# A change to a kernel

A Trainium2 kernel in Tile for eight cores. Each change is traced through the code before it is run; then its result is given, and at the end why.

## The inputs

From the reference program:

~~~python
D_MODEL = 1024
BATCH = 1
SEQ = 1024
DEPTH = 1
N_META = 16
S5_WIDTH = D_MODEL // 2
S5_GROUP = 16
S5_GROUPS = S5_WIDTH // S5_GROUP
S5_STATE = 64
N_HEADS = D_MODEL // 128
HEAD_DIM = 64
V_DIM = 2 * HEAD_DIM
ATTN_WIDTH = N_HEADS * V_DIM
QK_WIDTH = N_HEADS * 2 * HEAD_DIM
REL_BUCKETS = 32
REL_MAX_DIST = 128
Q_BLOCK = 128
D_FF = 4 * D_MODEL
EPS = 1e-6
OFF_U = 0
OFF_Q = OFF_U + S5_WIDTH
OFF_K = OFF_Q + QK_WIDTH
OFF_V = OFF_K + QK_WIDTH
OFF_GS = OFF_V + ATTN_WIDTH
OFF_GA = OFF_GS + D_MODEL
IN_COLS = OFF_GA + D_MODEL
kernel_name = "hybrid_s5_diffattn_gated_encoder"
~~~

The reference program's inputs, by name, type and shape, before any split over the cores:

~~~text
x: bfloat16 [1, 1024, 1024]
meta_tokens: bfloat16 [16, 1024]
rel_bias_table: bfloat16 [32, 8]
norm_mix: bfloat16 [1, 1024]
w_in: bfloat16 [1, 1024, 5632]
s5_lambda_re: bfloat16 [1, 2, 32, 64]
s5_lambda_im: bfloat16 [1, 2, 32, 64]
s5_log_step: bfloat16 [1, 2, 32]
s5_b_re: bfloat16 [1, 2, 32, 64, 16]
s5_b_im: bfloat16 [1, 2, 32, 64, 16]
s5_c_re: bfloat16 [1, 2, 32, 16, 64]
s5_c_im: bfloat16 [1, 2, 32, 16, 64]
s5_d: bfloat16 [1, 512]
w_glu_a: bfloat16 [1, 512, 1024]
w_glu_b: bfloat16 [1, 512, 1024]
q_norm: bfloat16 [1, 64]
k_norm: bfloat16 [1, 64]
lambda_q1: bfloat16 [1, 64]
lambda_k1: bfloat16 [1, 64]
lambda_q2: bfloat16 [1, 64]
lambda_k2: bfloat16 [1, 64]
attn_subln: bfloat16 [1, 128]
w_attn_out: bfloat16 [1, 1024, 1024]
w_o: bfloat16 [1, 1024, 1024]
norm_ff: bfloat16 [1, 1024]
w_ff1: bfloat16 [1, 1024, 4096]
w_ff2: bfloat16 [1, 4096, 1024]
~~~

## The kernel

This version passes the check below. Parts that the changes do not touch are left out, as marked.

~~~python
import math
import numpy as np
import concourse.bass as bass
import concourse.tile as tile
from concourse import mybir
F32 = mybir.dt.float32
BF = mybir.dt.bfloat16
FH = mybir.dt.float16
AF = mybir.ActivationFunctionType
OP = mybir.AluOpType
AX = mybir.AxisListType
GR = [list(range(8))]
EPS = 1e-6
MAGIC = 12582912.0
NPOS = 1040
NCH = 130
NPW = 19
GC = 0.044715 * 1.5957691216057308
ALL = ("core_a", "core_b", "hbm")
def input_shard_spec():
    return {
        "s5_lambda_re": (None, None, ALL, None),
# ... lines 23 to 40 left out
def kernel(tc: tile.TileContext, ins: dict, outs: list) -> None:
    nc = tc.nc
    V, A, G, PE, SP = nc.vector, nc.scalar, nc.gpsimd, nc.tensor, nc.sync
# ... lines 44 to 52 left out
        ok = delta <= 1023
# ... lines 54 to 68 left out
    frow = nc.dram_tensor("frow_d", [2176], BF)
    pid = nc.partition_id()
    W = ins["w_in"][0].rearrange("(o p) c -> p o c", p=128)
    X = ins["x"][0]
    with tc.sbuf_pool(name="cst", bufs=1) as cst, \
            tc.sbuf_pool(name="ring", bufs=7) as ring, \
            tc.psum_pool(name="ps", bufs=2) as ps:
        def PT(shape, dt=F32):
            return ps.tile(shape, dt, name="tr", tag="tr")
        pmc = [0]
        def PM(shape, dt=F32, k=None):
            if k is None:
                k = pmc[0] % 2
                pmc[0] += 1
            return ps.tile(shape, dt, name="mm", tag="mm%d" % k, bufs=1)
        def PS(shape, dt=F32):
            return ps.tile(shape, dt, name="S", tag="S")
        ck = cst.tile([128, 384], FH, name="ck")
        idb = cst.tile([128, 128], BF, name="idb")
        idh = ck[:, 0:128]
        blk = ck[:, 128:256]
        one = ck[:, 256:384]
        nmix = cst.tile([128, 8], BF, name="nmix")
        nmixf = cst.tile([128, 8], F32, name="nmixf")
        nff = cst.tile([128, 8], BF, name="nff")
        nfff = cst.tile([128, 8], F32, name="nfff")
        hng = cst.tile([128, 8, 128], FH, name="hng")
        hnL = cst.tile([128, 8, 128], FH, name="hnL")
        epst = cst.tile([128, 1], F32, name="epst")
        xo = cst.tile([128, 1024], BF, name="xo")
        oT = hnL
        oR = cst.tile([128, 8, 128], FH, name="oR")
        yL = cst.tile([64, 8, 128], BF, name="yL")
        yR = cst.tile([64, 8, 128], BF, name="yR")
        yF = cst.tile([128, 4, 128], BF, name="yF")
        sg = cst.tile([128, 2, 8, 128], FH, name="sg")
        NB = 7
# ... lines 106 to 119 left out
        def load(j, pool=None, dep=None, tag=None):
            shp, src = loads[j]
            if pool is None:
                t = ring.tile(shp, BF, name="ws", tag="ws")
            elif tag:
                t = pool.tile(shp, BF, name=tag, tag=tag)
            else:
                t = pool.tile(shp, BF, name="w2_%d" % j)
            if dep is not None:
                G.tensor_copy(t[0:1, 0, 0:1], dep)
            q = shp[1] // 4
            for b in range(4):
                SP.dma_start(out=t[:, q * b:q * b + q], in_=src[:, q * b:q * b + q])
            chunks[j] = t
        p0c = tc.sbuf_pool(name="p0", bufs=1, side="right")
        p0 = p0c.__enter__()
        with tc.sbuf_pool(name="p1", bufs=1) as p1:
            wraw = p0.tile([128, 8, 448], BF, name="wraw")
            wq = p0.tile([128, 8, 448], FH, name="wq")
            mt = p0.tile([16, 1024], BF, name="mt")
            ohs = p0.tile([32, 17 * 128], FH, name="ohs")
            tab = p0.tile([32, 1], BF, name="tab")
            fc = p1.tile([128, 4 * NPW + NCH], F32, name="fc")
            par = p1.tile([128, 3, 4], BF, name="par")
            Bt = p1.tile([128, 2, 4, 16], BF, name="Bt")
            Ct = p1.tile([16, 2, 4, 128], BF, name="Ct", tag="ct")
            Dt = p1.tile([16, 4], BF, name="Dt")
            lq = p1.tile([128, 4, 64], BF, name="lq")
            gqk = p1.tile([128, 2], BF, name="gqk")
            gsub = p1.tile([128, 1], BF, name="gsub")
# ... lines 150 to 181 left out
            nc.scalar.preload_act_table_set("natural_log_exp_and_others")
            V.memset(epst[:], EPS)
            V.tensor_copy(idb[:], idh)
            V.tensor_copy(nmixf[:], nmix[:])
            hnX = [p0.tile([128, 8, 4, 128], FH, name="hnX%d" % h) for h in range(2)]
            hnM = p0.tile([128, 8, 16], FH, name="hnM")
            def norm(n, src, dst):
                ss = p0.tile([128, 1], F32, name="ss", tag="ss", bufs=2)
                rr = p0.tile([128, 1], F32, name="rr", tag="rr", bufs=2)
                jk = p0.tile([128, 1024], BF, name="junk", tag="junk")
                xr = p0.tile([128, 1024], FH, name="xr", tag="xr", bufs=2)
                A.activation(out=jk[:n], in_=src, func=AF.Square, accum_out=ss[:n])
                A.activation(out=rr[:n], in_=ss[:n], func=AF.Ln, scale=1.0 / 1024, bias=epst[:n])
                A.activation(out=rr[:n], in_=rr[:n], func=AF.Exp, scale=-0.5)
                V.tensor_scalar(xr[:n], src, rr[:n], None, OP.mult)
                for h in range(2):
                    pt = PT([128, 4, 128], FH)
                    for d in range(4):
                        PE.transpose(pt[:, d, 0:n], xr[:n, 512 * h + 128 * d:512 * h + 128 * d + 128], idh[:n, 0:n])
                    if h == 0:
                        V.tensor_copy(dst[:, 4 * h:4 * h + 4, 0:n], pt[:, :, 0:n])
                    else:
                        A.activation(out=dst[:, 4 * h:4 * h + 4, 0:n], in_=pt[:, :, 0:n], func=AF.Copy)
            def wfold(d, lo, hi, dve):
                if dve:
                    V.tensor_scalar(wq[:, d, lo:hi], wraw[:, d, lo:hi], nmixf[:, d:d + 1], None, OP.mult)
                else:
                    A.activation(out=wq[:, d, lo:hi], in_=wraw[:, d, lo:hi], func=AF.Copy, scale=nmixf[:, d:d + 1])
            def st(shape, dt=F32, nm=None, **kw):
                return p1.tile(shape, dt, name=nm, **kw)
            NT = NPW + NCH
# ... lines 213 to 247 left out
            qT = p1.tile([128, 1024], FH, name="qT")
            kT = p1.tile([128, NPOS], FH, name="kT")
            uT = p1.tile([128, 528], BF, name="uT")
            Ut = p1.tile([128, 4, NCH], BF, name="Ut")
            vu = p1.tile([128, 9, 192], BF, name="vu")
            gk1 = p1.tile([128, 1], F32, name="gk1")
            gq = p1.tile([128, 1], F32, name="gq")
            gsb = p1.tile([128, 1], F32, name="gsb")
            def half(pm, wlo, whi, h, c0=0):
                m = whi - wlo
                for c in range(c0, c0 + len(pm)):
                    for d in range(4):
                        PE.matmul(pm[c - c0][0:m, :], lhsT=wq[:, 4 * h + d, wlo:whi], rhs=hnX[h][:, 4 * c:4 * c + 4, d],
                                  start=(h == 0 and d == 0), stop=(h == 1 and d == 3))
            def rmsA(pm, n, onesm):
                sq = p0.tile([128, 512], BF, name="sq", tag="sq", bufs=4)
                A.activation(out=sq[:, 0:n], in_=pm[:, 0:n], func=AF.Square)
                return sq
            def rmsM(sq, n, onesm, pool):
                p2 = pool([128, 512])
                PE.matmul(p2[:, 0:n], lhsT=onesm, rhs=sq[:, 0:n], start=True, stop=True)
                return p2
            def rmsB(pm, p2, n, gain, out):
                rs = p0.tile([128, 512], F32, name="rs", tag="xr", bufs=2)
                A.activation(out=rs[:, 0:n], in_=p2[:, 0:n], func=AF.Ln, bias=epst[:])
                A.activation(out=rs[:, 0:n], in_=rs[:, 0:n], func=AF.Exp, scale=-0.5)
                V.scalar_tensor_tensor(out, pm[:, 0:n], gain[:], rs[:, 0:n], OP.mult, OP.mult)
            def rmsB2(pm, p2, gain, out):
                rs = [p0.tile([128, 512], F32, name="rs", tag="xr", bufs=2) for c in range(2)]
                for c in range(2):
                    A.activation(out=rs[c][:], in_=p2[c][:], func=AF.Ln, bias=epst[:])
                for c in range(2):
                    A.activation(out=rs[c][:], in_=rs[c][:], func=AF.Exp, scale=-0.5)
                    V.scalar_tensor_tensor(out[c], pm[c], gain[:], rs[c][:], OP.mult, OP.mult)
            def qrev(t, i):
                return qT[64 * t:64 * t + 64, 896 - 128 * i:1024 - 128 * i]
            def bias_rows():
                pf = PM([128, 512])
                for ch in range(17):
                    PE.matmul(pf[:, ch:ch + 1], lhsT=ohs[:, 128 * ch:128 * ch + 128], rhs=tab[:],
                              start=True, stop=True)
                fs = p1.tile([128, 17], BF, name="fs")
                V.tensor_copy(fs[:], pf[:, 0:17])
                SP.dma_start(out=bass.AP(frow, 0, [[17, 128], [1, 17]]), in_=fs[:])
# ... lines 292 to 300 left out
            Z = st([128, 2, 4, 16, 16], BF, nm="Z")
            WT = st([128, 2, 4, 128], BF, nm="WT")
# ... lines 303 to 314 left out
            SB = st([128, 2, 4, NCH], BF, nm="SB")
# ... lines 316 to 325 left out
            late = {}
            def s5_rt():
                late["Rt"] = st([128, 8, 112], FH, nm="Rt", tag="pg")
                G.memset(late["Rt"][:], 0.0)
                G.tensor_copy(late["Rt"][:, :, 48:64], idh.rearrange("p (t c) -> p t c", t=8))
            def s5_bc():
                V.tensor_tensor(pw[:, 0], mg[:], tri[:, 1, :, 0:NPW], OP.mult)
                V.tensor_tensor(pw[:, 1], mg[:], tri[:, 0, :, 0:NPW], OP.mult)
# ... lines 334 to 360 left out
                V.tensor_tensor(Bc[:, 1], b[2][:], b[3][:], OP.add)
            def bw(a, lo, n):
                return pw[:, a, :, lo:lo + n][:, :, :, None].to_broadcast([128, 4, n, 16])
            def bc(t, a, n):
                return t[:, a][:, :, None, :].to_broadcast([128, 4, n, 16])
            def s5_c():
                pc = PM([128, 2, 64], BF)
                for a in range(2):
                    for s in range(4):
                        PE.transpose(pc[:, a, 16 * s:16 * s + 16], Ct[:, a, s], idb[0:16, 0:16])
                pcv = pc[:].rearrange("p a (s c) -> p a s c", s=4)
                V.tensor_copy(Cs[:, 0], pcv[:, 0])
                V.tensor_scalar(Cs[:, 1], pcv[:, 1], -1.0, None, OP.mult)
            def s5_wi(a):
                x1, x2 = w1t[:, :, 0:8], w2t[:, :, 0:8]
                V.tensor_tensor(x1, bw(0, 9, 8), bc(Bc, a, 8), OP.mult)
                V.tensor_tensor(x2, bw(1, 9, 8), bc(Bc, 1 - a, 8), OP.mult)
                V.tensor_tensor(Wi[:, a], x1, x2, OP.subtract if a == 0 else OP.add)
            def s5_z():
                for a in range(2):
                    G.tensor_tensor(z1t[:], bw(0, 0, 9), bc(Cs, a, 9), OP.mult)
                    G.tensor_tensor(z2t[:], bw(1, 0, 9), bc(Cs, 1 - a, 9), OP.mult)
                    for dr in range(2):
                        zlo = 7 - 7 * dr
                        G.tensor_tensor(Z[:, a, 2 * dr:2 * dr + 2, zlo:zlo + 9], z1t[:, 2 * dr:2 * dr + 2],
                                        z2t[:, 2 * dr:2 * dr + 2], OP.add if a == 0 else OP.subtract)
                G.tensor_copy(r8v[:], r8[:, :, None].to_broadcast([128, 4, NCH]))
                G.memset(r8v[:, :, 0:1], 0.0)
            def s5_wt():
                for a in range(2):
                    pw_ = PT([128, 4, 128], BF)
                    for s in range(4):
                        PE.transpose(pw_[:, s], Wi[:, a, s].rearrange("p t c -> p (t c)"), idb[:])
                    A.activation(out=WT[:, a], in_=pw_[:], func=AF.Copy)
            def s5_h():
                ph = [PM([128, 512]) for _ in range(2)]
                for gp in range(2):
                    for g2 in range(2):
# ... lines 399 to 419 left out
            def s5_h3():
                Hs = late["Hs"]
                for t in range(8):
                    SP.dma_start(out=Tt[16 * t:16 * t + 16], in_=Hs[:, :, (7 - t) * 16:(7 - t) * 16 + 128])
            def s5_u():
                pus = []
                pus = [PM([128, 4, 66]) for _ in range(2)]
                for g in range(4):
                    for t in range(8):
                        for h in range(2):
                            lo = 16 * h
                            PE.matmul(pus[h][:, g, 0:66 - 2 * h],
                                      lhsT=Pg[64 * h:64 * h + 64, g, (7 - t) * 16:(7 - t) * 16 + 128],
                                      rhs=uT[64 * h:64 * h + 64, lo:][:, t::8], start=(t == 0), stop=(t == 7))
                return pus
            def s5_u2(pus):
                for h in range(2):
                    A.activation(out=Ut[:, :, 66 * h:66 + 64 * h], in_=pus[h][:, :, 0:66 - 2 * h], func=AF.Copy)
            def s5_b(dr):
                v4 = lambda t, dr: t.rearrange("p (d g) k -> p d g k", d=2)[:, dr]
                pbs = []
                for a in range(2):
                    pb = PT([128, 512])
                    for gp in range(2):
                        for g2 in range(2):
                            rhs = Ut[:, 2 * gp + g2, :] if dr == 0 else Ut[:, 2 * gp + g2, ::-1]
                            PE.matmul(pb[64 * g2:64 * g2 + 64, gp * NCH:gp * NCH + NCH],
                                      lhsT=WT[:, a, gp + 2 * dr, 64 * g2:64 * g2 + 64], rhs=rhs,
                                      start=True, stop=True)
                    pbs.append(pb[:, 0:2 * NCH].rearrange("p (g k) -> p g k", g=2))
                return pbs
            def s5_b2(dr, pbs):
                v4 = lambda t, dr: t.rearrange("p (d g) k -> p d g k", d=2)[:, dr]
                V.tensor_tensor(v4(xx[:, 0], dr), pbs[0], v4(Ec, dr), OP.mult)
                V.tensor_tensor(v4(tA[:, 1], dr), pbs[0], v4(Es, dr), OP.mult)
                V.tensor_tensor(v4(tA[:, 0], dr), pbs[1], v4(Es, dr), OP.mult)
                V.tensor_tensor(v4(xx[:, 1], dr), pbs[1], v4(Ec, dr), OP.mult)
                G.tensor_tensor(v4(xx[:, 0], dr), v4(xx[:, 0], dr), v4(tA[:, 0], dr), OP.add)
                G.tensor_tensor(v4(xx[:, 1], dr), v4(xx[:, 1], dr), v4(tA[:, 1], dr), OP.subtract)
            def s5_scan():
                f4 = lambda t: t.rearrange("p s k -> p (s k)")
                for a in range(2):
                    V.tensor_tensor_scan(f4(sS[:, a]), f4(r8v[:]), f4(xx[:, a]), 0.0, OP.mult, OP.add)
                G.tensor_tensor(xx[:, 0], sS[:, 0], Ec, OP.mult)
                G.tensor_tensor(xx[:, 1], sS[:, 0], Es, OP.mult)
                G.tensor_tensor(tA[:, 0], sS[:, 1], Es, OP.mult)
                G.tensor_tensor(tA[:, 1], sS[:, 1], Ec, OP.mult)
                G.tensor_tensor(SB[:, 0], xx[:, 0], tA[:, 0], OP.subtract)
                G.tensor_tensor(SB[:, 1], xx[:, 1], tA[:, 1], OP.add)
            y1, y2 = y12[:, 0], y12[:, 1]
            def s5_y(g2):
                py = PM([128, 2, 128], k=1)
                for gp in range(2):
                    g = 2 * gp + g2
                    o = py[:, gp]
                    PE.matmul(o, lhsT=Tt[:, g], rhs=Ut[:, g, 2:130], start=True, stop=False)
                    n = 0
                    for dr in range(2):
                        s = gp + 2 * dr
                        for a in range(2):
                            zl = Z[64 * g2:64 * g2 + 64, a, s, 8 - 8 * dr:16 - 8 * dr].rearrange("p t c -> p (t c)")
                            n += 1
                            if dr == 0:
                                PE.matmul(o, lhsT=zl, rhs=SB[64 * g2:64 * g2 + 64, a, s, 1:129],
                                          start=False, stop=False)
                            else:
                                PE.matmul(o[:, 0:127], lhsT=zl, rhs=SB[64 * g2:64 * g2 + 64, a, s, 126::-1],
                                          start=False, stop=(n == 4))
                return py
            def s5_y2(g2, py):
                a1, a2 = [t.rearrange("p (a b) k -> p b a k", b=2)[:, g2] for t in (y1, y2)]
                V.tensor_copy(a1, py[:])
                G.tensor_tensor(a2, a1, a1, OP.mult)
                G.tensor_scalar(a2, a2, 1.0 / 0.044715, None, OP.add)
                G.tensor_tensor(a2, a2, a1, OP.mult)
                G.tensor_scalar(a2, a2, -40.0 / GC, None, OP.max)
            def s5_gelu():
                A.activation(out=y2, in_=y2, func=AF.Exp, scale=-GC)
            def s5_gelu1():
                A.activation(out=y2, in_=y2, func=AF.Ln, bias=1.0)
            def s5_gelu2():
                A.activation(out=y2, in_=y2, func=AF.Exp, scale=-1.0)
                G.tensor_tensor(yo[:], y1, y2, OP.mult)
            def s5_place(h):
                pl = PM([128, 4, 128], k=1)
                for t in range(4):
                    for g in range(4):
                        PE.matmul(pl[0:64, t], lhsT=late["Rt"][:, 4 * h + t, (3 - g) * 16:(3 - g) * 16 + 64],
                                  rhs=yo[:, g], start=(g == 0), stop=(g == 3))
                return pl
            def s5_place2(h, pl, eng):
                o = yL[:].rearrange("p s (k t) -> p t (s k)", t=8)[:, 4 * h:4 * h + 4]
                if eng == "v":
                    V.tensor_copy(o, pl[0:64])
                else:
                    A.activation(out=o, in_=pl[0:64], func=AF.Copy)
# ... lines 516 to 523 left out
            Bi = p1.tile([128, 1936], BF, name="Bi")
            def spin(n):
                pw0 = PM([128, 512])
                for _ in range(n):
                    PE.matmul(pw0[:], lhsT=hnL[:, 0], rhs=hnL[:, 0:4], start=True, stop=True)
            norm(128, xo[:], hnL)
            with tc.collective(replica_groups=GR, shared_outs=[hnX[0][:], hnX[1][:]], sems=2) as cc:
                inc = [cc.remote_dma_broadcast_einops(hnX[h][:], hnL[:, 4 * h:4 * h + 4], remote_sem=cc.sems[h],
                                                      repeat="R p a f -> S p R a f") for h in range(2)]
                A.activation(out=dtm[:], in_=par[:, 2], func=AF.Exp)
                bias_rows()
                late_loads()
                for a, nm in enumerate(("s5_b_re", "s5_b_im")):
                    G.dma_start(out=Bt[:, a], in_=bass.AP(ins[nm], 0, [[16, 128], [2048, 4], [1, 16]]))
                for a, nm in enumerate(("s5_c_re", "s5_c_im")):
                    G.dma_start(out=Ct[:, a].rearrange("c s (g p) -> c (s g) p", g=2),
                                in_=bass.AP(ins[nm], 0, [[64, 16], [1024, 8], [1, 64]]))
                G.dma_start(out=Dt[:], in_=bass.AP(ins["s5_d"], 0, [[1, 16], [16, 4]]))
                spin(5)
                s5_pre()
                norm(16, mt[:], hnM)
                s5_const()
                for d in range(8):
                    wfold(d, 0, 256, d % 2 == 0)
                spin(4)
                s5_trig()
                for h in range(2):
                    cc.wait_inc(cc.sems[h], inc[h], acquire=[hnX[h][:]])
            for j in range(NB):
                load(j, dep=hnX[1][0:1, 0, 0, 0:1])
            V.memset(gk1[:], 1.0)
            pk = PS([128, 2, 512])
            pq = PS([128, 2, 512])
            pk2, pq2 = [[t[:, c] for c in range(2)] for t in (pk, pq)]
            def vproj(i2):
                pv = PT([128, 2, 192])
                for i in range(2):
                    for d in range(8):
                        PE.matmul(pv[:, i], lhsT=hnX[d // 4][:, 2 * i2 + i, d % 4], rhs=wq[:, d, 256:448],
                                  start=(d == 0), stop=(d == 7))
                V.tensor_copy(vu[:, 2 * i2:2 * i2 + 2], pv[:])
            half(pk2, 128, 256, 0)
            half(pq2, 0, 128, 0)
            pmm = PT([128, 512])
            for d in range(8):
                PE.matmul(pmm[:, 0:16], lhsT=wq[:, d, 128:256], rhs=hnM[:, d], start=(d == 0), stop=(d == 7))
            s5_c()
            sqm = rmsA(pmm[:, 0:16], 16, blk)
            s5_bc()
            s5_z()
            G.tensor_tensor(hng[:], hnL[:], nmixf[:, :, None].to_broadcast([128, 8, 128]), OP.mult)
            for d in range(8):
                wfold(d, 256, 448, True)
            half(pk2, 128, 256, 1)
            sk = [rmsA(pk2[c], 512, blk) for c in range(2)]
            half(pq2, 0, 128, 1)
            sq_ = [rmsA(pq2[c], 512, blk) for c in range(2)]
            p2m = rmsM(sqm, 16, blk, PT)
            rmsB(pmm[:, 0:16], p2m, 16, gk1, kT[:, 0:16])
            mk = [rmsM(sk[c], 512, blk, PM) for c in range(2)]
            rmsB2(pk2, mk, gk1, [kT[:, 16 + 512 * c:528 + 512 * c] for c in range(2)])
            V.tensor_tensor(gq[:], gqk[:, 0:1], gqk[:, 1:2], OP.mult)
            V.tensor_scalar(gq[:], gq[:], 0.125, None, OP.mult)
            V.tensor_scalar(gsb[:], gsub[:], 0.8, None, OP.mult)
            vproj(0)
            mq = [rmsM(sq_[c], 512, blk, PM) for c in range(2)]
            vproj(1)
            rmsB2(pq2, mq, gq, [qT[:, 512 - 512 * c:1024 - 512 * c][:, ::-1] for c in range(2)])
            vproj(2)
            vproj(3)
            pvm = PT([128, 512])
            for d in range(8):
                PE.matmul(pvm[0:16, 0:192], lhsT=hnM[:, d], rhs=wq[:, d, 256:448], start=(d == 0), stop=(d == 7))
            V.tensor_copy(vu[0:16, 8], pvm[0:16, 0:192])
            SM = p1.tile([128, 2, 8, 16], F32, name="SM")
            MM = p1.tile([128, 2, 8], F32, name="MM")
            for t in range(2):
                pm_ = PT([128, 8, 16])
                for i in range(8):
                    PE.matmul(pm_[:, 7 - i], lhsT=qrev(t, i),
                              rhs=kT[64 * t:64 * t + 64, 0:16], start=True, stop=True)
                V.scalar_tensor_tensor(SM[:, t], pm_[:], -1.0,
                                       Bi[:, 0:1024].rearrange("p (i m) -> p i m", m=128)[:, :, 0:16],
                                       OP.mult, OP.subtract)
            V.tensor_reduce(MM[:], SM[:], AX.X, OP.min)
            def gate(x, big=None):
                c, mh = x // 2, x % 2
                w = chunks[c]
                pg = big([128, 4, 128])[:, 0:2] if big else PM([128, 2, 128], k=1)[:]
                for m in range(2):
                    for d in range(8):
                        PE.matmul(pg[:, m], lhsT=w[:, d, 256 * mh + 128 * m:256 * mh + 128 * m + 128], rhs=hng[:, d],
                                  start=(d == 0), stop=(d == 7))
                if mh:
                    load(c + 13)
                def fin():
                    o = sg[:, c // 2, 4 * (c % 2) + 2 * mh:4 * (c % 2) + 2 * mh + 2]
                    A.activation(out=o, in_=pg, func=AF.Copy)
                return fin
            st_ = [dict(e=[None, None], dg=[None, None]) for _ in range(8)]
            def score(i):
                if i > 7:
                    return
                q = st_[i]
                q["rc"] = p1.tile([128, 2], F32, name="rc", tag="rc", bufs=3)
                q["pS"] = [PS([128, 1024]) for _ in range(2)]
                q["Sb"] = [p1.tile([128, NPOS], F32, name="Sb", tag="Sb", bufs=2) for _ in range(2)]
                q["mn"] = [p1.tile([128, 1], F32, name="mn", tag="mn", bufs=4) for _ in range(2)]
                for c in range(2):
                    for t in range(2):
                        PE.matmul(q["pS"][t][:, 512 * c:512 * c + 512], lhsT=qrev(t, i),
                                  rhs=kT[64 * t:64 * t + 64, 16 + 512 * c:528 + 512 * c], start=True, stop=True)
            def ttr(i, t):
                q = st_[i]
                V.tensor_tensor_reduce(out=q["Sb"][t][:, 0:1024], in0=q["pS"][t][:],
                                       in1=Bi[:, 912 - 128 * i:912 - 128 * i + 1024], scale=-1.0,
                                       scalar=MM[:, t, 7 - i:8 - i], op0=OP.add, op1=OP.min, accum_out=q["mn"][t][:])
                V.tensor_copy(q["Sb"][t][:, 1024:], SM[:, t, 7 - i])
            def expo(i, t):
                q = st_[i]
                e = p1.tile([128, NPOS], FH, name="e", tag="ex", bufs=6)
                s = p1.tile([128, 1], F32, name="s", tag="s", bufs=4)
                A.activation(out=e[:], in_=q["Sb"][t][:], func=AF.Exp, scale=-1.0, bias=q["mn"][t][:], accum_out=s[:])
                q["e"][t] = e
                q["s%d" % t] = s
            def diag(i, t):
                q = st_[i]
                rc = q["rc"]
                V.reciprocal(rc[:, t:t + 1], q["s%d" % t][:])
                d_ = p1.tile([128, 128], FH, name="dg", tag="dg", bufs=4)
                if t == 1:
                    V.tensor_scalar(d_[:], idh, rc[:, t:t + 1], nlam[:], OP.mult, OP.mult)
                else:
                    V.tensor_scalar(d_[:], idh, rc[:, t:t + 1], None, OP.mult)
                q["dg"][t] = d_
            def wtr_half(i, h, po=None):
                q = st_[i]
                def wtr(o, c0, n):
                    for t in range(2):
                        PE.matmul(o, lhsT=q["e"][t][:, c0:c0 + n], rhs=q["dg"][t][:], start=(t == 0), stop=(t == 1))
                if h == 0:
                    q["pt"] = []
                pt = PT([128, 4, 128])
                for kt in range(4):
                    wtr(pt[:, kt], 512 * h + 128 * kt, 128)
                q["pt"].append(pt)
                if h:
                    q["mb"] = po
                    wtr(po[0:16, 2], 1024, 16)
            def evac(i, dve=False):
                q = st_[i]
                wT = p1.tile([128, 9, 128], FH, name="wT", tag="wT", bufs=1)
                q["wT"] = wT
                A.activation(out=wT[0:16, 8], in_=q["mb"][0:16, 2], func=AF.Copy)
                A.activation(out=wT[:, 0:4], in_=q["pt"][0][:], func=AF.Copy)
                if dve:
                    V.tensor_copy(wT[:, 4:8], q["pt"][1][:])
                else:
                    A.activation(out=wT[:, 4:8], in_=q["pt"][1][:], func=AF.Copy)
            def pvm_(i, po):
                q = st_[i]
                q["po"] = po
                for kt in range(9):
                    n = 128 if kt < 8 else 16
                    PE.matmul(po[:, 0], lhsT=vu[0:n, kt, 0:128], rhs=q["wT"][0:n, kt], start=(kt == 0), stop=(kt == 8))
            def subA(i):
                q = st_[i]
                sq = p1.tile([128, 128], BF, name="sqo", tag="sqo", bufs=2)
                A.activation(out=sq[:], in_=q["po"][:, 0], func=AF.Square)
                q["sq"] = sq
            def subM(i):
                q = st_[i]
                PE.matmul(q["po"][:, 1], lhsT=one, rhs=q["sq"][:], start=True, stop=True)
            def subL(i):
                q = st_[i]
                rs = p1.tile([128, 128], F32, name="rso", tag="rso", bufs=2)
                A.activation(out=rs[:], in_=q["po"][:, 1], func=AF.Ln, bias=epst[:])
                A.activation(out=rs[:], in_=rs[:], func=AF.Exp, scale=-0.5)
                q["rs"] = rs
            def subB(i):
                q = st_[i]
                V.scalar_tensor_tensor(oT[:, i, ::-1], q["po"][:, 0], gsb[:], q["rs"][:], OP.mult, OP.mult)
            def ok(i):
                return 0 <= i < 8
            score(0)
            pyt = {}
            pT = PT([128, 5, 128], BF)
            PE.transpose(pT[0:64, 4, 0:16], vu[0:16, 8, 128:192], idb[0:16, 0:16])
            for i in range(4):
                for h in range(2):
                    PE.transpose(pT[64 * h:64 * h + 64, i], vu[:, 4 * h + i, 128:192], idb[:])
            A.activation(out=uT[0:64, 0:16], in_=pT[0:64, 4, 0:16], func=AF.Copy)
            A.activation(out=uT[:, 16:528], in_=pT[:, 0:4], func=AF.Copy)
            p0c.__exit__(None, None, None)
            ringBc = tc.sbuf_pool(name="ringB", bufs=6, side="right", reuse_waits="tile")
            ringB = ringBc.__enter__()
            for cj in range(7, 10):
                load(cj, ringB, tag="wb")
            ld = p1.tile([128, 2], F32, name="ld")
            lj = p1.tile([128, 64], F32, name="lj")
            nlam = p1.tile([128, 1], F32, name="nlam")
            for a in range(2):
                V.tensor_tensor_reduce(out=lj[:], in0=lq[:, 2 * a], in1=lq[:, 2 * a + 1], scale=1.0, scalar=0.0,
                                       op0=OP.mult, op1=OP.add, accum_out=ld[:, a:a + 1])
            A.activation(out=ld[:], in_=ld[:], func=AF.Exp)
            pyt["u"] = s5_u()
            fg = [gate(x, big=PT) for x in range(2)]
            for j in range(8):
                ttr(j, 0)
                if j:
                    diag(j - 1, 1)
                if j == 1:
                    s5_b2(0, pyt["b"])
                expo(j, 0)
                if j == 0:
                    s5_u2(pyt["u"])
                    for f in fg:
                        f()
                if ok(j - 3):
                    subL(j - 3)
                if j == 6:
                    s5_gelu1()
                if ok(j - 2):
                    evac(j - 2, dve=(j % 2 == 1))
                if j == 6:
                    s5_gelu2()
                fin = None
                if j == 4:
                    pyt[0] = s5_y(0)
                elif j == 5:
                    s5_y2(1, pyt[1])
                elif j == 7:
                    pyt["p"] = s5_place(0)
                if j in (2, 3, 5, 6):
                    fin = gate({2: 2, 3: 3, 5: 4, 6: 5}[j])
                ttr(j, 1)
                expo(j, 1)
                if ok(j - 3):
                    subB(j - 3)
                if j == 7:
                    s5_place2(0, pyt["p"], "v")
                diag(j, 0)
                if j == 4:
                    s5_y2(0, pyt[0])
                if j == 0:
                    V.tensor_tensor(nlam[:], ld[:, 1:2], ld[:, 0:1], OP.subtract)
                    V.tensor_scalar(nlam[:], nlam[:], 0.2, None, OP.subtract)
                    s5_wi(0)
                    s5_wi(1)
                score(j + 1)
                if j == 0:
                    pyt["h"] = s5_h()
                    s5_h2(pyt["h"])
                    s5_wt()
                    pyt["b"] = s5_b(0)
                if j == 1:
                    s5_h2b(pyt["h"])
                    s5_h3()
                    for cj in range(10, 13):
                        load(cj, ringB, tag="wb")
                    s5_b2(1, s5_b(1))
                po = PM([128, 4, 128], k=0) if j else None
                if ok(j - 2):
                    pvm_(j - 2, po)
                    subA(j - 2)
                if ok(j - 1):
                    wtr_half(j - 1, 0)
                if ok(j - 2):
                    subM(j - 2)
                if ok(j - 1):
                    wtr_half(j - 1, 1, po)
                if fin:
                    fin()
                if j == 1:
                    pass
                elif j == 2:
                    s5_scan()
                    s5_rt()
                elif j == 4:
                    pyt[1] = s5_y(1)
                elif j == 5:
                    s5_gelu()
                elif j == 7:
                    pyt["p"] = s5_place(1)
            diag(7, 1)
            subL(5)
            evac(6, dve=True)
            s5_place2(1, pyt["p"], "v")
            s5_a2a()
            subB(5)
            f6 = gate(6, big=PS)
            po = PM([128, 4, 128], k=0)
            wtr_half(7, 0)
            pvm_(6, po)
            subA(6)
            wtr_half(7, 1, po)
            subM(6)
            f7 = gate(7)
            evac(7, dve=True)
            subL(6)
            subB(6)
            s5_yf()
            po = PS([128, 4, 128])
            pvm_(7, po)
            subA(7)
            f6()
# ... lines 830 to 836 left out
        with tc.sbuf_pool(name="p2", bufs=1, reuse_waits="tile") as p2:
            m2 = p2.tile([128, 8, 128], F32, name="m2")
            Mt = p2.tile([128, 8, 128], BF, name="Mt")
            sb = p2.tile([128, 8, 128], F32, name="sb")
# ... lines 841 to 871 left out
            h2 = p2.tile([128, 1024], F32, name="h2")
            h2b = p2.tile([128, 1024], BF, name="h2b")
# ... lines 874 to 878 left out
            h2g = p2.tile([128, 8, 128], BF, name="h2g")
# ... lines 880 to 895 left out
            ss2 = p2.tile([128, 1], F32, name="ss2")
            jk2 = p2.tile([128, 1024], BF, name="jk2")
# ... lines 898 to 901 left out
            fT = p2.tile([128, 32, 128], BF, name="fT")
            for c in range(8):
# ... lines 904 to 908 left out
                rl = p2.tile([128, 4, 128], BF, name="rl", tag="rl", bufs=2)
# ... lines 910 to 912 left out
            og = [p2.tile([128, 8, w], BF, name="og%d" % c) for c, w in pieces]
            for n, (c, w) in enumerate(pieces):
# ... lines 915 to 919 left out
                ob = p2.tile([128, w], BF, name="ob%d" % n)
# ... lines 921 to 930 left out
~~~

## The check

Each version is built for the chip and then run in the instruction-level simulator with its race detector on. The run must end, and the outputs must be finite and agree with the reference within bounds. A version can fail by a data race, a semaphore race, a deadlock, NaN or inf, wrong values, a read of memory that it has not written, or a refusal by the build. The simulator fills memory that was never written with NaN and refuses most reads of bytes that still belong to an earlier tile. Tile gives a tile its slot at its first write; tiles of one tag take their slots in the order in which the code first writes them, while other ready work may be reordered; a deadlock over slots is found when the kernel is built. The race detector takes semaphore waits and drains, with what follows from them, as order. Queue order serves between TensorE's matmuls and transposes, except in the row-tile case below; on another engine it does not order a compute instruction's write after an earlier compute instruction's read, whatever the distance. It also counts as data races, when nothing orders them, two engines on one PSUM bank and 32-partition quadrant, reads included; two matmuls from different row tiles of one tiling mode into one bank and quadrant; and two Pool instructions in which different Q7 cores both read or both write the same 16 partitions, the cores being counted from each operand's start partition. A wait on an engine's compute instruction covers its earlier compute instructions. Most reads of SBUF or PSUM bytes last written under another tensor's name are refused, padding included.

## Change 1, to the kernel above

~~~diff
--- before.py
+++ after.py
@@ -184,7 +184,7 @@
             V.tensor_copy(idb[:], idh)
             V.tensor_copy(nmixf[:], nmix[:])
             hnX = [p0.tile([128, 8, 4, 128], FH, name="hnX%d" % h) for h in range(2)]
-            hnM = p0.tile([128, 8, 16], FH, name="hnM")
+            hnM = p0.tile([128, 8, 32], FH, name="hnM")
             def norm(n, src, dst):
                 ss = p0.tile([128, 1], F32, name="ss", tag="ss", bufs=2)
                 rr = p0.tile([128, 1], F32, name="rr", tag="rr", bufs=2)
@@ -202,11 +202,12 @@
                         V.tensor_copy(dst[:, 4 * h:4 * h + 4, 0:n], pt[:, :, 0:n])
                     else:
                         A.activation(out=dst[:, 4 * h:4 * h + 4, 0:n], in_=pt[:, :, 0:n], func=AF.Copy)
-            def wfold(d, lo, hi, dve):
-                if dve:
-                    V.tensor_scalar(wq[:, d, lo:hi], wraw[:, d, lo:hi], nmixf[:, d:d + 1], None, OP.mult)
-                else:
-                    A.activation(out=wq[:, d, lo:hi], in_=wraw[:, d, lo:hi], func=AF.Copy, scale=nmixf[:, d:d + 1])
+            def wfold(d, lo, hi):
+                V.tensor_scalar(wq[:, d, lo:hi], wraw[:, d, lo:hi], nmixf[:, d:d + 1], None, OP.mult)
+            def wfold_vu():
+                for h in range(2):
+                    G.tensor_tensor(wq[:, 4 * h:4 * h + 4, 256:448], wraw[:, 4 * h:4 * h + 4, 256:448],
+                                    nmixf[:, 4 * h:4 * h + 4, None].to_broadcast([128, 4, 192]), OP.mult)
             def st(shape, dt=F32, nm=None, **kw):
                 return p1.tile(shape, dt, name=nm, **kw)
             NT = NPW + NCH
@@ -272,13 +273,10 @@
                 A.activation(out=rs[:, 0:n], in_=p2[:, 0:n], func=AF.Ln, bias=epst[:])
                 A.activation(out=rs[:, 0:n], in_=rs[:, 0:n], func=AF.Exp, scale=-0.5)
                 V.scalar_tensor_tensor(out, pm[:, 0:n], gain[:], rs[:, 0:n], OP.mult, OP.mult)
-            def rmsB2(pm, p2, gain, out):
-                rs = [p0.tile([128, 512], F32, name="rs", tag="xr", bufs=2) for c in range(2)]
-                for c in range(2):
-                    A.activation(out=rs[c][:], in_=p2[c][:], func=AF.Ln, bias=epst[:])
-                for c in range(2):
-                    A.activation(out=rs[c][:], in_=rs[c][:], func=AF.Exp, scale=-0.5)
-                    V.scalar_tensor_tensor(out[c], pm[c], gain[:], rs[c][:], OP.mult, OP.mult)
+            def sqV(pm):
+                sq = p0.tile([128, 512], BF, name="sq", tag="sq", bufs=4)
+                V.tensor_tensor(sq[:], pm, pm, OP.mult)
+                return sq
             def qrev(t, i):
                 return qT[64 * t:64 * t + 64, 896 - 128 * i:1024 - 128 * i]
             def bias_rows():
@@ -373,9 +371,9 @@
                 V.tensor_scalar(Cs[:, 1], pcv[:, 1], -1.0, None, OP.mult)
             def s5_wi(a):
                 x1, x2 = w1t[:, :, 0:8], w2t[:, :, 0:8]
-                V.tensor_tensor(x1, bw(0, 9, 8), bc(Bc, a, 8), OP.mult)
-                V.tensor_tensor(x2, bw(1, 9, 8), bc(Bc, 1 - a, 8), OP.mult)
-                V.tensor_tensor(Wi[:, a], x1, x2, OP.subtract if a == 0 else OP.add)
+                G.tensor_tensor(x1, bw(0, 9, 8), bc(Bc, a, 8), OP.mult)
+                G.tensor_tensor(x2, bw(1, 9, 8), bc(Bc, 1 - a, 8), OP.mult)
+                G.tensor_tensor(Wi[:, a], x1, x2, OP.subtract if a == 0 else OP.add)
             def s5_z():
                 for a in range(2):
                     G.tensor_tensor(z1t[:], bw(0, 0, 9), bc(Cs, a, 9), OP.mult)
@@ -388,7 +386,7 @@
                 G.memset(r8v[:, :, 0:1], 0.0)
             def s5_wt():
                 for a in range(2):
-                    pw_ = PT([128, 4, 128], BF)
+                    pw_ = PM([128, 4, 128], BF, k=1)
                     for s in range(4):
                         PE.transpose(pw_[:, s], Wi[:, a, s].rearrange("p t c -> p (t c)"), idb[:])
                     A.activation(out=WT[:, a], in_=pw_[:], func=AF.Copy)
@@ -526,11 +524,14 @@
                 pw0 = PM([128, 512])
                 for _ in range(n):
                     PE.matmul(pw0[:], lhsT=hnL[:, 0], rhs=hnL[:, 0:4], start=True, stop=True)
+            G.memset(hnM[:], 0.0)
+            G.memset(vu[0:96, 8], 0.0)
             norm(128, xo[:], hnL)
             with tc.collective(replica_groups=GR, shared_outs=[hnX[0][:], hnX[1][:]], sems=2) as cc:
                 inc = [cc.remote_dma_broadcast_einops(hnX[h][:], hnL[:, 4 * h:4 * h + 4], remote_sem=cc.sems[h],
                                                       repeat="R p a f -> S p R a f") for h in range(2)]
                 A.activation(out=dtm[:], in_=par[:, 2], func=AF.Exp)
+                spin(5)
                 bias_rows()
                 late_loads()
                 for a, nm in enumerate(("s5_b_re", "s5_b_im")):
@@ -539,66 +540,79 @@
                     G.dma_start(out=Ct[:, a].rearrange("c s (g p) -> c (s g) p", g=2),
                                 in_=bass.AP(ins[nm], 0, [[64, 16], [1024, 8], [1, 64]]))
                 G.dma_start(out=Dt[:], in_=bass.AP(ins["s5_d"], 0, [[1, 16], [16, 4]]))
-                spin(5)
+                spin(7)
+                for d in range(8):
+                    wfold(d, 0, 256)
+                norm(16, mt[:], hnM[:, :, 16:32])
                 s5_pre()
-                norm(16, mt[:], hnM)
                 s5_const()
-                for d in range(8):
-                    wfold(d, 0, 256, d % 2 == 0)
-                spin(4)
+                spin(6)
                 s5_trig()
                 for h in range(2):
                     cc.wait_inc(cc.sems[h], inc[h], acquire=[hnX[h][:]])
             for j in range(NB):
                 load(j, dep=hnX[1][0:1, 0, 0, 0:1])
             V.memset(gk1[:], 1.0)
+            wfold_vu()
             pk = PS([128, 2, 512])
             pq = PS([128, 2, 512])
             pk2, pq2 = [[t[:, c] for c in range(2)] for t in (pk, pq)]
+            pvs = {}
             def vproj(i2):
-                pv = PT([128, 2, 192])
+                pv = pvs[i2] = PT([128, 2, 192])
                 for i in range(2):
                     for d in range(8):
                         PE.matmul(pv[:, i], lhsT=hnX[d // 4][:, 2 * i2 + i, d % 4], rhs=wq[:, d, 256:448],
                                   start=(d == 0), stop=(d == 7))
-                V.tensor_copy(vu[:, 2 * i2:2 * i2 + 2], pv[:])
+            def vev(i2, dve):
+                if dve:
+                    V.tensor_copy(vu[:, 2 * i2:2 * i2 + 2], pvs[i2][:])
+                else:
+                    A.activation(out=vu[:, 2 * i2:2 * i2 + 2], in_=pvs[i2][:], func=AF.Copy)
             half(pk2, 128, 256, 0)
             half(pq2, 0, 128, 0)
             pmm = PT([128, 512])
             for d in range(8):
-                PE.matmul(pmm[:, 0:16], lhsT=wq[:, d, 128:256], rhs=hnM[:, d], start=(d == 0), stop=(d == 7))
-            s5_c()
+                PE.matmul(pmm[:, 0:16], lhsT=wq[:, d, 128:256], rhs=hnM[:, d, 16:32], start=(d == 0), stop=(d == 7))
             sqm = rmsA(pmm[:, 0:16], 16, blk)
-            s5_bc()
-            s5_z()
-            G.tensor_tensor(hng[:], hnL[:], nmixf[:, :, None].to_broadcast([128, 8, 128]), OP.mult)
-            for d in range(8):
-                wfold(d, 256, 448, True)
             half(pk2, 128, 256, 1)
             sk = [rmsA(pk2[c], 512, blk) for c in range(2)]
+            p2m = rmsM(sqm, 16, blk, PT)
             half(pq2, 0, 128, 1)
-            sq_ = [rmsA(pq2[c], 512, blk) for c in range(2)]
-            p2m = rmsM(sqm, 16, blk, PT)
+            s5_bc()
+            sq_ = [sqV(pq2[c]) for c in range(2)]
             rmsB(pmm[:, 0:16], p2m, 16, gk1, kT[:, 0:16])
+            s5_c()
+            s5_z()
+            s5_wi(0)
+            s5_wi(1)
+            G.tensor_tensor(hng[:], hnL[:], nmixf[:, :, None].to_broadcast([128, 8, 128]), OP.mult)
             mk = [rmsM(sk[c], 512, blk, PM) for c in range(2)]
-            rmsB2(pk2, mk, gk1, [kT[:, 16 + 512 * c:528 + 512 * c] for c in range(2)])
+            rsk = [p0.tile([128, 512], F32, name="rs", tag="xr", bufs=2) for c in range(2)]
+            rsq = [p0.tile([128, 512], F32, name="rq", tag="rq%d" % c) for c in range(2)]
+            for c in range(2):
+                A.activation(out=rsk[c][:], in_=mk[c][:], func=AF.Ln, bias=epst[:])
+            mq = [rmsM(sq_[c], 512, blk, PM) for c in range(2)]
+            vproj(0)
+            vproj(1)
+            for c in range(2):
+                A.activation(out=rsq[c][:], in_=mq[c][:], func=AF.Ln, bias=epst[:])
             V.tensor_tensor(gq[:], gqk[:, 0:1], gqk[:, 1:2], OP.mult)
             V.tensor_scalar(gq[:], gq[:], 0.125, None, OP.mult)
             V.tensor_scalar(gsb[:], gsub[:], 0.8, None, OP.mult)
-            vproj(0)
-            mq = [rmsM(sq_[c], 512, blk, PM) for c in range(2)]
-            vproj(1)
-            rmsB2(pq2, mq, gq, [qT[:, 512 - 512 * c:1024 - 512 * c][:, ::-1] for c in range(2)])
-            vproj(2)
-            vproj(3)
-            pvm = PT([128, 512])
-            for d in range(8):
-                PE.matmul(pvm[0:16, 0:192], lhsT=hnM[:, d], rhs=wq[:, d, 256:448], start=(d == 0), stop=(d == 7))
-            V.tensor_copy(vu[0:16, 8], pvm[0:16, 0:192])
+            for c in range(2):
+                A.activation(out=rsq[c][:], in_=rsq[c][:], func=AF.Exp, scale=-0.5)
+                V.scalar_tensor_tensor(qT[:, 512 - 512 * c:1024 - 512 * c][:, ::-1], pq2[c], gq[:], rsq[c][:],
+                                       OP.mult, OP.mult)
+            for c in range(2):
+                A.activation(out=rsk[c][:], in_=rsk[c][:], func=AF.Exp, scale=-0.5)
+                V.scalar_tensor_tensor(kT[:, 16 + 512 * c:528 + 512 * c], pk2[c], gk1[:], rsk[c][:], OP.mult, OP.mult)
+            vev(0, False)
+            vev(1, False)
             SM = p1.tile([128, 2, 8, 16], F32, name="SM")
             MM = p1.tile([128, 2, 8], F32, name="MM")
             for t in range(2):
-                pm_ = PT([128, 8, 16])
+                pm_ = PM([128, 8, 16])
                 for i in range(8):
                     PE.matmul(pm_[:, 7 - i], lhsT=qrev(t, i),
                               rhs=kT[64 * t:64 * t + 64, 0:16], start=True, stop=True)
@@ -669,23 +683,22 @@
                 q["pt"].append(pt)
                 if h:
                     q["mb"] = po
-                    wtr(po[0:16, 2], 1024, 16)
+                    wtr(po[:, 2], 912, 128)
             def evac(i, dve=False):
                 q = st_[i]
                 wT = p1.tile([128, 9, 128], FH, name="wT", tag="wT", bufs=1)
                 q["wT"] = wT
-                A.activation(out=wT[0:16, 8], in_=q["mb"][0:16, 2], func=AF.Copy)
+                A.activation(out=wT[:, 8], in_=q["mb"][:, 2], func=AF.Copy)
                 A.activation(out=wT[:, 0:4], in_=q["pt"][0][:], func=AF.Copy)
-                if dve:
-                    V.tensor_copy(wT[:, 4:8], q["pt"][1][:])
-                else:
+                if not dve:
                     A.activation(out=wT[:, 4:8], in_=q["pt"][1][:], func=AF.Copy)
+            def evacV(i):
+                V.tensor_copy(st_[i]["wT"][:, 4:8], st_[i]["pt"][1][:])
             def pvm_(i, po):
                 q = st_[i]
                 q["po"] = po
                 for kt in range(9):
-                    n = 128 if kt < 8 else 16
-                    PE.matmul(po[:, 0], lhsT=vu[0:n, kt, 0:128], rhs=q["wT"][0:n, kt], start=(kt == 0), stop=(kt == 8))
+                    PE.matmul(po[:, 0], lhsT=vu[:, kt, 0:128], rhs=q["wT"][:, kt], start=(kt == 0), stop=(kt == 8))
             def subA(i):
                 q = st_[i]
                 sq = p1.tile([128, 128], BF, name="sqo", tag="sqo", bufs=2)
@@ -707,85 +720,92 @@
                 return 0 <= i < 8
             score(0)
             pyt = {}
-            pT = PT([128, 5, 128], BF)
-            PE.transpose(pT[0:64, 4, 0:16], vu[0:16, 8, 128:192], idb[0:16, 0:16])
-            for i in range(4):
-                for h in range(2):
-                    PE.transpose(pT[64 * h:64 * h + 64, i], vu[:, 4 * h + i, 128:192], idb[:])
-            A.activation(out=uT[0:64, 0:16], in_=pT[0:64, 4, 0:16], func=AF.Copy)
-            A.activation(out=uT[:, 16:528], in_=pT[:, 0:4], func=AF.Copy)
-            p0c.__exit__(None, None, None)
-            ringBc = tc.sbuf_pool(name="ringB", bufs=6, side="right", reuse_waits="tile")
-            ringB = ringBc.__enter__()
-            for cj in range(7, 10):
-                load(cj, ringB, tag="wb")
             ld = p1.tile([128, 2], F32, name="ld")
             lj = p1.tile([128, 64], F32, name="lj")
             nlam = p1.tile([128, 1], F32, name="nlam")
-            for a in range(2):
-                V.tensor_tensor_reduce(out=lj[:], in0=lq[:, 2 * a], in1=lq[:, 2 * a + 1], scale=1.0, scalar=0.0,
-                                       op0=OP.mult, op1=OP.add, accum_out=ld[:, a:a + 1])
-            A.activation(out=ld[:], in_=ld[:], func=AF.Exp)
-            pyt["u"] = s5_u()
-            fg = [gate(x, big=PT) for x in range(2)]
+            vproj(2)
+            vproj(3)
             for j in range(8):
                 ttr(j, 0)
                 if j:
                     diag(j - 1, 1)
-                if j == 1:
-                    s5_b2(0, pyt["b"])
+                else:
+                    vev(2, True)
+                if j == 3:
+                    s5_scan()
+                    s5_rt()
                 expo(j, 0)
-                if j == 0:
-                    s5_u2(pyt["u"])
-                    for f in fg:
-                        f()
                 if ok(j - 3):
                     subL(j - 3)
-                if j == 6:
+                if j == 7:
                     s5_gelu1()
                 if ok(j - 2):
                     evac(j - 2, dve=(j % 2 == 1))
-                if j == 6:
+                if j == 7:
                     s5_gelu2()
                 fin = None
-                if j == 4:
+                if j == 5:
                     pyt[0] = s5_y(0)
-                elif j == 5:
-                    s5_y2(1, pyt[1])
-                elif j == 7:
-                    pyt["p"] = s5_place(0)
-                if j in (2, 3, 5, 6):
-                    fin = gate({2: 2, 3: 3, 5: 4, 6: 5}[j])
                 ttr(j, 1)
+                if j == 0:
+                    vev(3, True)
+                    pvm = PT([128, 512])
+                    for d in range(8):
+                        PE.matmul(pvm[96:128, 0:192], lhsT=hnM[:, d], rhs=wq[:, d, 256:448],
+                                  start=(d == 0), stop=(d == 7))
                 expo(j, 1)
+                if ok(j - 2) and j % 2:
+                    evacV(j - 2)
                 if ok(j - 3):
                     subB(j - 3)
-                if j == 7:
-                    s5_place2(0, pyt["p"], "v")
                 diag(j, 0)
-                if j == 4:
+                if j == 5:
                     s5_y2(0, pyt[0])
+                elif j == 6:
+                    s5_y2(1, pyt[1])
                 if j == 0:
+                    for a in range(2):
+                        V.tensor_tensor_reduce(out=lj[:], in0=lq[:, 2 * a], in1=lq[:, 2 * a + 1], scale=1.0,
+                                               scalar=0.0, op0=OP.mult, op1=OP.add, accum_out=ld[:, a:a + 1])
+                    A.activation(out=ld[:], in_=ld[:], func=AF.Exp)
+                    V.tensor_copy(vu[96:128, 8], pvm[96:128, 0:192])
                     V.tensor_tensor(nlam[:], ld[:, 1:2], ld[:, 0:1], OP.subtract)
                     V.tensor_scalar(nlam[:], nlam[:], 0.2, None, OP.subtract)
-                    s5_wi(0)
-                    s5_wi(1)
                 score(j + 1)
                 if j == 0:
+                    pT = PT([128, 5, 128], BF)
+                    PE.transpose(pT[0:64, 4], vu[:, 8, 128:192], idb[:])
+                    for i in range(4):
+                        for h in range(2):
+                            PE.transpose(pT[64 * h:64 * h + 64, i], vu[:, 4 * h + i, 128:192], idb[:])
+                    A.activation(out=uT[0:64, 0:16], in_=pT[0:64, 4, 112:128], func=AF.Copy)
+                    A.activation(out=uT[:, 16:528], in_=pT[:, 0:4], func=AF.Copy)
+                    p0c.__exit__(None, None, None)
+                    ringBc = tc.sbuf_pool(name="ringB", bufs=6, side="right", reuse_waits="tile")
+                    ringB = ringBc.__enter__()
+                    for cj in range(7, 10):
+                        load(cj, ringB, tag="wb")
+                    pyt["u"] = s5_u()
+                    s5_u2(pyt["u"])
                     pyt["h"] = s5_h()
                     s5_h2(pyt["h"])
-                    s5_wt()
-                    pyt["b"] = s5_b(0)
                 if j == 1:
                     s5_h2b(pyt["h"])
                     s5_h3()
                     for cj in range(10, 13):
                         load(cj, ringB, tag="wb")
-                    s5_b2(1, s5_b(1))
+                    s5_wt()
+                    pyt["b"] = s5_b(0)
                 po = PM([128, 4, 128], k=0) if j else None
                 if ok(j - 2):
                     pvm_(j - 2, po)
                     subA(j - 2)
+                if 1 <= j <= 6:
+                    fin = gate(j - 1)
+                if j == 2:
+                    pyt["b"] = s5_b(1)
+                if j in (1, 2):
+                    s5_b2(j - 1, pyt["b"])
                 if ok(j - 1):
                     wtr_half(j - 1, 0)
                 if ok(j - 2):
@@ -794,20 +814,18 @@
                     wtr_half(j - 1, 1, po)
                 if fin:
                     fin()
-                if j == 1:
-                    pass
-                elif j == 2:
-                    s5_scan()
-                    s5_rt()
-                elif j == 4:
+                if j == 5:
                     pyt[1] = s5_y(1)
-                elif j == 5:
+                elif j == 6:
                     s5_gelu()
                 elif j == 7:
+                    pyt["p"] = s5_place(0)
+                    s5_place2(0, pyt["p"], "v")
                     pyt["p"] = s5_place(1)
             diag(7, 1)
             subL(5)
             evac(6, dve=True)
+            evacV(6)
             s5_place2(1, pyt["p"], "v")
             s5_a2a()
             subB(5)
@@ -820,6 +838,7 @@
             subM(6)
             f7 = gate(7)
             evac(7, dve=True)
+            evacV(7)
             subL(6)
             subB(6)
             s5_yf()
~~~

### Trace

1. The hunks in order.
 - `hnM` grows from 16 to 32 columns.
 - `wfold` becomes DVE only, and `wfold_vu` folds columns 256:448 on Pool.
 - `rmsB2` goes, and `sqV` comes: a DVE square of a PSUM slice into tag "sq".
 - `s5_wi` moves to Pool, and `s5_wt` moves from tag "tr" to mm1.
 - Memsets are added for `hnM` and `vu[0:96, 8]`; spins and the meta `norm` are reordered.
 - The projection section is reordered: `vproj` splits into matmuls and `vev`, new tiles "rq0"/"rq1" appear, and `pm_` moves to the mm tags.
 - The meta keys move to rows 112:128 of a full block: `wtr(po[:, 2], 912, 128)`, full `wT[:, 8]`, full `vu[:, 8]`.
 - `evacV` is split out of `evac`.
 - The attention loop is rescheduled, with p0's exit moved into j = 0.

2. Does the 32-wide `hnM` hold defined bytes? `G.memset(hnM[:], 0.0)` writes all of it. Then `norm(16, mt[:], hnM[:, :, 16:32])` writes `dst[:, 4*h:4*h+4, 0:16]`, which is columns 16:32 for d 0..7. `pmm` reads `hnM[:, d, 16:32]`. `pvm[96:128, 0:192]` takes `lhsT=hnM[:, d]`, K = 128 and M = 32, with output starting at partition 96, a legal column tile. Rows 96..111 become zero and 112..127 carry the 16 meta tokens.

3. Do the meta indices agree? `e` is 1040 wide with meta at 1024..1039. `wtr(po[:, 2], 912, 128)` puts column 912+p on partition p, so meta falls on p = 112..127. `vu[0:96, 8]` is zeroed by Pool and `vu[96:128, 8]` is copied from `pvm`, so rows 0..111 of block 8 are zero and 112..127 are meta. Columns 912..1023 of `e` are finite, and times zero they add nothing. For `uT`, `pT[0:64, 4, 112:128]` is the transpose of those rows. Every row of `vu[:, 8]` is written before the transpose and before `pvm_`. The layout is consistent.

4. Pool operands. `wfold_vu` reads `wraw` and a broadcast of `nmixf`, both SBUF, and writes `wq` in SBUF; the `hng` line has the same dtype mix. `s5_wi` touches `pw`, `Bc`, `w1t`, `w2t` and `Wi`, all used as SBUF tiles. No Pool operand is in PSUM. Parts of `s5_bc` and the tags of those tiles are left out.

5. Can `sqV` square the q projection? The lines are `sq_ = [sqV(pq2[c]) for c in range(2)]` and `V.tensor_tensor(sq[:], pm, pm, OP.mult)`. `pq = PS([128, 2, 512])` lies in pool `ps`, a PSUM pool, and `pq2[c]` is `pq[:, c]`. So both tensor inputs of one VectorE instruction are in PSUM. The Trainium skill's PSUM page says a VectorE instruction may take at most one tensor input from PSUM; given two, trn2 reads the second as zeros and reports no error. Its exceptions are pointer scalars and the match-value pairs, and `tensor_tensor` is neither. The other DVE lines with a PSUM input keep to one: `s5_b2` pairs `pbs` with `Ec`/`Es`, `ttr` pairs `pS` with `Bi`, and `subB` pairs `po` with `rs`. The removed code squared `pq2[c]` by `A.activation(... AF.Square)`, with a single input.

6. Following it with numbers. The product is pq × 0 = 0 for every element and both c, so `sq` is zero. `mq[c]` from `rmsM` with `blk` is then zero. `Ln` with bias 1e-6 gives about -13.8, and `Exp` with scale -0.5 gives about 1000. `qT` becomes `pq2 * gq * 1000` instead of division by the head rms. `epst` keeps the log finite and `MM`/`mn` shift the scores before `Exp`. For rms values near one, scores grow by about three orders of magnitude and the softmax collapses towards single keys. The attention output is wrong.

7. Do the "tr" slots (2) cycle? `pmm` and `p2m` are freed by `rmsB`. `vproj(0)` and `vproj(1)` take both slots and are freed by `vev(0)` and `vev(1)`. `vproj(2)` and `vproj(3)` follow, freed by `vev(2)` and `vev(3)` in j = 0; `pvm` and `pT` come next. In j = 1, `s5_b(0)` takes both and `s5_b2(0)` frees them before `wtr_half(0, 0)`. In j = 2, `evac(0)` precedes `s5_b(1)`, and `s5_b2(1)` precedes `wtr_half(1, 0)`. In j = 7, `evac(5, dve=True)` and `evacV(5)` precede `wtr_half(6, 0)`. No cycle.

8. mm0 and mm1 (one slot each). `mk` is read by the `rsk` Ln before `mq` is written, `mq` by the `rsq` Ln, then `pm_` twice. At j = 1, `s5_h2b` is coded before `s5_wt` on mm1, then `gate(0)`; parts of `s5_h` and its evacuations are left out. At j = 5: `s5_y(0)`, `s5_y2(0)`, `gate(4)`, `fin()`, `s5_y(1)`, whose reader is `s5_y2(1)` in j = 6 before `gate(5)`. Each reader stands before the next writer.

9. Does `wT` (bufs=1) get all its parts? Odd j calls `evac(j-2, dve=True)` and then `evacV(j-2)` before `pvm_(j-2)`; even j writes 4:8 on ACT. `evac(6)` and `evac(7)` have their `evacV`. Complete.

10. Does moving p0's exit lose a reader? The last p0 readers are the `pvm` matmuls on `hnM` and `wq`, coded before the exit in j = 0; the `pT` transposes read `vu` in p1. `nlam` is ready in j = 0 and first used by `diag(0, 1)` in j = 1.

11. Space. The two "rq" tiles add 4096 bytes and `hnM` 256 bytes per partition in p0. Several p1 tiles are left out, so the total cannot be formed.

12. Weighing. Indices, slots and evacuations hold. The fault is `sqV`: it is independent of schedule and reaches every q value. By the stated behaviour no error is raised and the second input is zero, so the forecast is finite wrong values. A refusal at build of the illegal operand pair is the next most likely outcome; the printed lines do not show such a check.

Verdict before the run: it gives wrong values (chance of passing: 22 in 100).

### Result

The version was refused by the build.

~~~text
AssertionError: tensor_tensor: in0 and in1 cannot both be in PSUM; an instruction reads at most one non-scalar input from PSUM (copy one to SBUF first)
~~~

## Trying a fix

Step 5 found it: in0 and in1 of the message's tensor_tensor are both `pm` in `sqV`, the PSUM slice `pq2[c]`. One factor has to come from SBUF; `sq` can hold that copy, so the square stays on VectorE without another tile.

~~~diff
--- before.py
+++ after.py
@@ -276,5 +276,6 @@
             def sqV(pm):
                 sq = p0.tile([128, 512], BF, name="sq", tag="sq", bufs=4)
-                V.tensor_tensor(sq[:], pm, pm, OP.mult)
+                V.tensor_copy(sq[:], pm)
+                V.tensor_tensor(sq[:], sq[:], pm, OP.mult)
                 return sq
             def qrev(t, i):
~~~

The multiply now has one PSUM input, and its output covers exactly its SBUF input. Rounding one factor to BF adds a small error, averaged over the head before the rms. No space or slot is added. The refusal came early in the build, so a fault in the moved p0 exit, the p0 space total, the single-slot mm tags or the new Pool work could still show; steps 7 to 10 found none there. Chance of passing: 74 in 100.

The patched version was refused by the build.

~~~text
ValueError: Not enough space for pool "p1" with 83.78125 kb per partition, max_allocated=0 in MemoryType.SB. There was 82.78125 kb per partition left
Pool allocated at kernel.py:136
~~~

### A second try, on top of the first

The first fault is gone; a space fault that it hid now shows. Pool "p1" needs 83.78125 kb per partition and 82.78125 kb is left: 1024 bytes short. The change gives p1 no new tile; it enlarges p0, which is open when p1 is placed. There `hnM` gains 256 bytes, and the `rsq` line adds tags "rq0" and "rq1", 512 F32 or 2048 bytes each: the 4352 bytes of step 11. A repair has to take back at least 1024 bytes. Tag "junk" in p0 holds 1024 BF, also 2048 bytes, and only `norm` prints a use of it, as a never-read output of Square, both calls coded earlier. `rsq[0]` can take that slot. Narrowing `hnM` frees too little, and sharing tag "xr" would queue four live tiles on two slots.

~~~diff
--- before.py
+++ after.py
@@ -591,5 +591,5 @@
             mk = [rmsM(sk[c], 512, blk, PM) for c in range(2)]
             rsk = [p0.tile([128, 512], F32, name="rs", tag="xr", bufs=2) for c in range(2)]
-            rsq = [p0.tile([128, 512], F32, name="rq", tag="rq%d" % c) for c in range(2)]
+            rsq = [p0.tile([128, 512], F32, name="rq", tag=("junk", "rq1")[c]) for c in range(2)]
             for c in range(2):
                 A.activation(out=rsk[c][:], in_=mk[c][:], func=AF.Ln, bias=epst[:])
~~~

p0 shrinks by 2048 bytes, 1024 more than the shortage. By the likely 8192-byte chunks, six slots of `ringB` take 49152 bytes on the same side, less than p0 still does, so they should not bind. The slot's earlier tiles end at ScalarE's Square, and the Ln rewrites the whole width before the Exp reads it, so no cycle or stale read arises. Scheduling, race and slot faults past this allocation remain untested and carry most of the doubt. Chance of passing: 72 in 100.

The patched version passed the check.

The run confirms both edits together: the operand pair is accepted, p1 fits, and the values hold; the patched version was not run on a chip. The patch cures the fault for the check and gives up one factor's F32 precision. The chunk size, and that no other line uses tag "junk", were assumptions about left-out lines. The first forecast's "steps 7 to 10 found none there" is false for two items: step 11 left the space total open, and step 4 treats Pool operands.

## Why change 1 failed

The rule on the operands comes from the build, and the Trainium skill's PSUM page gives the same limit for VectorE: an instruction reads at most one non-scalar input from PSUM. Before the change, ScalarE squared `pq2[c]` through a single input, so no such pair arose there. It fires while the kernel is being built, so no instruction of this version ran.

The run of the first patched version showed a second fault of the same change. Pools that are open together share one partition's SBUF, and a tag keeps its bytes for as long as its pool is open. So new tags in `p0` reduce what `p1` can take, even where their tiles are written late. Before the change p0 was 4352 bytes smaller, which was enough for `p1`.

On a chip. The build refuses this version, so no program exists and nothing reaches a chip.

The trace in hindsight. Step 5 found the line and the rule. The wrong turn is step 6, "Following it with numbers", which assumed that the operand pair would get past the builder because the skill page says that the hardware reports no error. That sentence describes silicon, not the build. Step 12 repeats it: "a refusal at build of the illegal operand pair is the next most likely outcome; the printed lines do not show such a check". Absence of the check from kernel code was taken as evidence, though a builder's check would not be printed there. The operand pair is static, and the check's own description lists a refusal by the build; a refusal is met before any value, so it should have ranked first. The softmax collapse in step 6 is not run.

Step 11's counts hold, and the total indeed cannot be formed from the printed lines. Its growth was still an open risk, which step 12 left out of the weighing; the run of the first patched version showed it to be a fault. Step 4 is wrong that the `hng` line has the same dtype mix as `wfold_vu`: `hnL` is FH while `wraw` is BF, though both lines multiply by the F32 `nmixf` and write FH; neither refusal turns on it. The slots and evacuations of steps 7 to 9 and the exit of step 10 agree with the passing run of the patched version, which differs from the change only in `sqV` and in the tag of `rsq[0]`.

To carry over. When a change gives a VectorE `tensor_tensor` new operands, as when a square moves there from an ACT activation, check whether both inputs are in PSUM, the same operand twice included: that pair is refused at build, so forecast that before any effect on values. Where the change also adds tags to an open pool and the space total cannot be formed, keep a refusal for space in the weighing.
